# A change to a kernel

A Trainium2 kernel in raw Bass. Each change is traced through the code before it is run; then its result is given, and at the end why.

## The inputs

From the reference program:

~~~python
D_MODEL = 1024
BATCH = 1
SEQ = 1024
DEPTH = 1
D_RNN = 512
N_RNN_BLOCKS = 8
RNN_BLOCK = D_RNN // N_RNN_BLOCKS
CONV_WIDTH = 4
LRU_C = 8.0
N_HEADS = 8
HEAD_DIM = 64
D_ATTN = N_HEADS * HEAD_DIM
N_IDX_HEADS = 8
IDX_DIM = 64
MAX_TOPK = 256
Q_BLOCK = 128
D_MIX = D_RNN + D_ATTN
SPLITS = (D_RNN, D_RNN, D_ATTN, HEAD_DIM, HEAD_DIM, D_ATTN, N_IDX_HEADS * IDX_DIM, IDX_DIM, N_IDX_HEADS)
D_IN = sum(SPLITS)
EPS = 1e-6
kernel_name = "hymba_rglru_dsa_adaln_block"
_drawn_inputs = setup_inputs
def setup_inputs(seed: int = 0) -> dict:
    key = jax.random.key(seed)
    ks = jax.random.split(key, 16)
    f32 = jnp.float32
    x = jax.random.normal(ks[0], (BATCH, SEQ, D_MODEL), f32)
    c = jax.random.normal(ks[1], (BATCH, D_MODEL), f32)
    norm_g = 1.0 + 0.02 * jax.random.normal(ks[2], (DEPTH, D_MODEL), f32)
    ada_w = jax.random.normal(ks[3], (DEPTH, D_MODEL, 3 * D_MODEL), f32) * (0.5 * D_MODEL ** -0.5)
    ada_b = 0.02 * jax.random.normal(ks[4], (DEPTH, 3 * D_MODEL), f32)
    w_in = jax.random.normal(ks[5], (DEPTH, D_MODEL, D_IN), f32) * (D_MODEL ** -0.5)
    conv_w = jax.random.normal(ks[6], (DEPTH, CONV_WIDTH, D_RNN), f32) * (CONV_WIDTH ** -0.5)
    conv_b = 0.02 * jax.random.normal(ks[7], (DEPTH, D_RNN), f32)
    lru_wx = jax.random.normal(ks[8], (DEPTH, N_RNN_BLOCKS, RNN_BLOCK, RNN_BLOCK), f32) * (RNN_BLOCK ** -0.5)
    lru_bx = 0.02 * jax.random.normal(ks[9], (DEPTH, D_RNN), f32)
    lru_wa = jax.random.normal(ks[10], (DEPTH, N_RNN_BLOCKS, RNN_BLOCK, RNN_BLOCK), f32) * (RNN_BLOCK ** -0.5)
    lru_ba = 0.02 * jax.random.normal(ks[11], (DEPTH, D_RNN), f32)
    a_c = jax.random.uniform(ks[12], (DEPTH, D_RNN), f32, 0.9, 0.999)
    a0 = a_c ** (1.0 / LRU_C)
    lru_a = jnp.log(a0) - jnp.log1p(-a0)
    w_out = jax.random.normal(ks[13], (DEPTH, D_MIX, D_MODEL), f32) * (D_MIX ** -0.5)
    final_g = 1.0 + 0.02 * jax.random.normal(ks[14], (D_MODEL,), f32)
    return {"x": x, "c": c, "norm_g": norm_g, "ada_w": ada_w, "ada_b": ada_b, "w_in": w_in,
            "conv_w": conv_w, "conv_b": conv_b, "lru_wx": lru_wx, "lru_bx": lru_bx,
            "lru_wa": lru_wa, "lru_ba": lru_ba, "lru_a": lru_a, "w_out": w_out, "final_g": final_g}
def setup_inputs(seed=0):
    import zlib
    import numpy as np
    out = dict(_drawn_inputs(seed))
    spreads = {}
    factors = {'norm_g': 8.0, 'conv_b': 3.405, 'lru_bx': 39.484, 'lru_ba': 41.867, 'final_g': 8.875}
    for name, (base, spread) in spreads.items():
        noise = np.random.default_rng([zlib.crc32(name.encode()), seed]).standard_normal(out[name].shape)
        drawn = base * np.exp(spread * noise) if base else spread * noise
        out[name] = __import__('jax').numpy.asarray(drawn.astype(out[name].dtype))
    for name, factor in factors.items():
        out[name] = (out[name] * factor).astype(out[name].dtype)
    return out
~~~

## The kernel

This version passes the check below. Parts that the changes do not touch are left out, as marked.

~~~python
from contextlib import ExitStack
import concourse.bass as bass
from concourse import mybir
F32 = mybir.dt.float32
F32R = mybir.dt.float32r
BF16 = mybir.dt.bfloat16
F16 = mybir.dt.float16
I32 = mybir.dt.int32
P = 128
S = 1024
D = 1024
KC = D // P
NT = S // P
HALF = 512
HD = 64
NH = 8
D_RNN = 512
CT = D_RNN // P
CONV = 4
LRU_C = 8.0
TOPK = 256
EPS = 1e-6
BIG = 3.0e38
MOD_GROUPS = [(0, KC // 2), (KC // 2, KC)]
LO_POOL = (2, 3)
LO_DVE = [k for k in range(KC) if k not in LO_POOL]
SEARCH_BITS = 31
COL = dict(xr=0, gr=512, q=1024, kv=1536, ga=1664, qi=2176, kiwi=2688)
D_IN = 2760
TILES = [("kiwi", 0, 72)] + [("qi", p, P) for p in range(4)]
# ... lines 31 to 33 left out
NJ = len(TILES)
J = {(kind, n): j for j, (kind, n, _) in enumerate(TILES)}
STEPS = {j: 1 if t[0] == "gate" else KC for j, t in enumerate(TILES)}
SLAB = {}
# ... lines 38 to 40 left out
SLAB_TILE = {w: j for j, w in SLAB.items()}
NW = len(SLAB)
SLAB_BUF = {w: w if w < 4 else (w - 1) % 3 for w in range(NW)}
SLAB_PREV = {w: max([v for v in range(w) if SLAB_BUF[v] == SLAB_BUF[w]], default=None) for w in range(NW)}
FIRST = 3
PROJ_PAIR = {j: j if j < FIRST else (j + 1) % 2 for j in range(NJ)}
PROJ_PREV = {j: max([i for i in range(j) if PROJ_PAIR[i] == PROJ_PAIR[j]], default=None) for j in range(NJ)}
PICK = [7, 6, 5, 4, 3, 2]
ACT_COLS = 3
PAIRS = ((7, 2), (6, 3), (5, 4))
UNITS = [(i, h) for h in range(NH) for a, b in PAIRS for i in (a, b)]
def keys_of(i):
    return (i + 1) * P
SCORE_OFF = {i: sum(keys_of(t) for t in range(2, i)) for i in range(2, NT)}
BIAS_OFF = {i: sum(keys_of(t) for t in range(i)) for i in range(NT)}
RAW_KINDS = ("kiwi", "qi", "kv", "q")
RAW_USE = [j for j, t in enumerate(TILES) if t[0] in RAW_KINDS]
EVAC = {j: n for n, j in enumerate(j for j, t in enumerate(TILES) if t[0] not in ("xr", "gr"))}
QS = [j for j in RAW_USE if TILES[j][0] in ("qi", "q")]
ATT = [1, 0, 4, 7, 6, 5, 3, 2]
LAG_T = 1
LAG_PV = LAG_T + 2
LAG_O = LAG_T + 3
LAG_Y = LAG_T + 10
LAG_OUT = LAG_T + 12
LAST_STEP = 64 + LAG_OUT
MASK_AT = {4 * c + 1: c for c in range(ACT_COLS)}
WO_START = 10
OUT_START = 20
PIECES = {g: [2 * (g - OUT_START), 2 * (g - OUT_START) + 1] for g in range(OUT_START, 2 * OUT_START - LAG_OUT)}
PIECES.update({g: [g - LAG_OUT] for g in range(2 * OUT_START - LAG_OUT, LAST_STEP)})
HEAD_UNITS = 2 * len(PICK)
FIRST_US = dict(PE=30.0, ACT=55.0, DVE=56.0, POOL=42.0, SP=40.0)
FIRST_STEP_US = (3.46, 0.1, 0.6)
SPLIT_US = 3.9
COUNT_A_US = (1.38, 1.27, 1.16)
COUNT_US = (0.98, 0.84, 0.71)
OWN_US = 0.45
UPDATE_US = 0.48
UPDATE_LAG = 0.8
TABLE = {"silu": "silu", "sig": "sigmoid", "decay": "sigmoid", "root": "sqrt"}
MASK_ORDER = (3, 4, 5, 0, 1, 2)
def stages():
    work = {}
    def add(engine, event, us, rank, *after):
        work[event] = (engine, us, rank, [a if isinstance(a[0], tuple) else (a, 0.1) for a in after])
    raw_use = [j for j, t in enumerate(TILES) if t[0] in RAW_KINDS]
    stacks = [j for j, t in enumerate(TILES) if t[0] in ("qi", "q")]
    for j, (kind, n, _) in enumerate(TILES):
# ... lines 90 to 103 left out
        if kind not in ("xr", "gr"):
            need = [done] + (rnn_free[-1:] if kind in RAW_KINDS else [])
            if kind in RAW_KINDS and raw_use.index(j):
                need.append(("after", raw_use[raw_use.index(j) - 1]))
            if kind == "qi" and stacks.index(j):
                need.append(("stack", stacks[stacks.index(j) - 1]))
            if (kind, n) == ("qi", 0):
                need.append(("wi",))
            if (kind, n) == ("q", 0):
                need += [("vtr",), ("after", J["gate", 0])]
            if kind == "kv":
                need.append(("idx", len(UNITS) - 1))
            if kind == "ga":
                need.append(("yr", CT - 1))
            add("ACT", ("evac", j), {"gate": 1.05, "kv": 3.1, "q": 1.05, "ga": 1.05}.get(kind, 2.1), 3, *need)
            need = [("evac", j)]
            if kind in ("qi", "q") and stacks.index(j):
                need.append(("stack", stacks[stacks.index(j) - 1]))
            if kind == "gate":
                need.append(("gateb",))
            if (kind, n) == ("q", 0):
                need.append(("vlo",))
            if kind != "ga":
                add("POOL", ("after", j), {"qi": 2.7, "q": 3.8}.get(kind, 2.45), 3, *need)
        if kind in ("kiwi", "kv"):
            add("SP", ("stack", j), 1.2, 1, ("after", j))
        if kind in ("qi", "q"):
# ... lines 131 to 154 left out
        need = [("kstep", SLAB_TILE[SLAB_PREV[w]], KC - 1)]
        if w > FIRST + 1:
            need.append((("load", w - 1), 0.0))
        add("SP", ("load", w), 0.7, 2, *need)
        add("POOL", ("split", w), SPLIT_US, 5, (("load", w), 5.0))
    add("PE", ("wi",), 0.9, 1, ("evac", 0), ("kstep", FIRST - 1, KC - 1))
    add("ACT", ("wi_out",), 0.3, 1, ("wi",))
    for u, (i, h) in enumerate(UNITS):
        n = keys_of(i)
        need = [(("stack", J["qi", h // 2]), 2.8), (("stack", J["kiwi", 0]), 2.8), ("wi_out",)]
# ... lines 165 to 197 left out
    before = []
# ... lines 199 to 203 left out
        before = [c]
# ... lines 205 to 226 left out
        engine, us = work[event][:2]
# ... lines 228 to 240 left out
ORDER = stages()
SLOT, PAIR, BEFORE = {}, {}, {}
# ... lines 243 to 247 left out
XT_BANK = [u % 4 if u < KC else 2 + u % 4 for u in range(2 * KC)]
IDX_SLOTS = max(SLOT["idx", u] for u in range(len(UNITS))) + 1
def pt_ring():
    uses = {}
    for g in range(LAST_STEP + 1):
        if g >= LAG_Y and (g - LAG_Y) % 8 == 0 and (g - LAG_Y) // 8 < NT:
            uses["Y", (g - LAG_Y) // 8, 0] = len(uses)
        if LAG_T <= g < 64 + LAG_T:
            i = ATT[(g - LAG_T) // 8]
            for b in range((keys_of(i) + HALF - 1) // HALF):
                uses["T", g - LAG_T, b] = len(uses)
    return uses
PT_USE = pt_ring()
def use_t(use):
    return sum(what == "T" and u < use for (what, n, b), u in PT_USE.items())
def last_t(g):
    return max(u for (what, n, b), u in PT_USE.items() if what == "T" and n == g)
PT_BY_USE = {u: key for key, u in PT_USE.items()}
def layer_kernel(nc, x, small, ada_w, ada_b, w_tiles, lru_wx, lru_wa, w_out, final_g, out):
    ALU = mybir.AluOpType
    ACT = mybir.ActivationFunctionType
    X = mybir.AxisListType.X
    with ExitStack() as ctx:
        def sem(name):
            return ctx.enter_context(nc.semaphore(name))
# ... lines 273 to 275 left out
        def region(size):
            at = free[0]
            free[0] += size
            assert free[0] <= end, (free[0], end)
            return at
        def sb(name, at, shape, dt=F32):
            t = nc.alloc_sbuf_tensor_at(name, shape, dt, offset=at)
            return t
        R_H = region(65536)
        ada = [[sb(f"ada{k}_{n}", R_H + 32768 * (k // 4) + 16384 * n + 4096 * (k % 4), [P, 2, D // 2]) for n in range(2)] for k in range(KC)]
        h_hi = sb("h_hi", R_H, [P, KC, S], F32R)
        h_lo = sb("h_lo", R_H + 32768, [P, KC, S], F32R)
# ... lines 288 to 290 left out
        R_W = region(24576)
# ... lines 292 to 298 left out
        R_Q = region(32768)
        x_sb = sb("x_sb", R_Q, [P, NT, D])
        qs = sb("qs", R_Q, [P, NH, S], F32R)
# ... lines 302 to 304 left out
        R_K = region(8192)
        key_hi = sb("key_hi", R_K, [P, S], F32R)
        key_lo = sb("key_lo", R_K + 4096, [P, S], F32R)
        R_V = region(4096)
        lru_w = sb("lru_w", R_V, [P, 2, CT, P])
        v_pair = sb("v_pair", R_V, [P, NT, P], F32R)
        R_S = region(4 * sum(keys_of(i) for i in range(2, NT)))
# ... lines 312 to 316 left out
        R_B = region(2 * sum(keys_of(i) for i in range(NT)))
# ... lines 318 to 321 left out
        R_R = region(12288)
        raw = sb("raw", R_R, [P, S])
        half_hi = sb("half_hi", R_R + 4096, [P, S], F32R)
        half_lo = sb("half_lo", R_R + 8192, [P, S], F32R)
# ... lines 326 to 337 left out
        R_YR = region(16384)
        R_GA = region(16384)
        xt = sb("xt", R_YR, [P, KC, S])
# ... lines 341 to 343 left out
        ga = sb("ga", R_GA, [P, 4, S])
        R_G = region(4096)
# ... lines 346 to 360 left out
        def tiny(n, dt=F32):
            used[0] += n
            assert used[0] <= 224
            t = tinies[:, used[0] - n:used[0]]
            return t if dt == F32 else t.bitcast(dt)
# ... lines 366 to 388 left out
        pairs = [ctx.enter_context(nc.psum_tensor(f"pair{b}", [P, 2 * HALF], F32)) for b in range(4)]
# ... lines 390 to 393 left out
        low, carry = (psum[7][:, ACT_COLS * n:ACT_COLS * (n + 1)].bitcast(I32) for n in (2, 3))
# ... lines 395 to 413 left out
        acc_ok = [sem(f"acc_ok{n}") for n in range(2)]
        mod_ok = sem("mod_ok")
        h_full = sem("h_full")
        h_lo_pool = sem("h_lo_pool")
        h_hi_ok = sem("h_hi_ok")
        h_lo_ok = sem("h_lo_ok")
        exp_a = sem("exp_a")
# ... lines 421 to 423 left out
        evac_done = sem("evac_done")
        wi_ps = sem("wi_ps")
        wi_ok = sem("wi_ok")
# ... lines 427 to 429 left out
        halves_ok = sem("halves_ok")
        stacked = sem("stacked")
        keyi_dup = sem("keyi_dup")
        key_dup = sem("key_dup")
        slot_done = sem("slot_done")
# ... lines 435 to 492 left out
        def bank(b, w=HALF):
            return psum[b][:, 0:w]
        def prob_of(g):
            return (prob[0], prob[1], prob_late if g >= 16 else prob_early)[g % 3]
        def f32(ap):
            return ap.bitcast(F32)
        def wait_low(engine, k):
            if k in LO_POOL:
                engine.wait_ge(h_lo_pool, LO_POOL.index(k) + 1)
            else:
                engine.wait_ge(h_lo_ok, LO_DVE.index(k) + 1)
        def slab_use(w):
            return sum(SLAB_BUF[v] == SLAB_BUF[w] for v in range(w + 1))
        block = ctx.enter_context(nc.Block())
        @block.sync
        def _(sp):
            def load_slab(w):
                kind, n, width = TILES[SLAB_TILE[w]]
                c0 = COL[kind] + n * P
                if w == FIRST:
                    sp.wait_ge(xt_ps, 2 * KC)
                if SLAB_PREV[w] is not None:
                    sp.wait_ge(proj_done, SLAB_TILE[SLAB_PREV[w]] + 1)
                src = w_tiles[:, KC * c0:KC * (c0 + width)].rearrange("p (k c) -> p k c", k=KC)
                sp.dma_start(w_raw[SLAB_BUF[w]][:, :, 0:width], src).then_inc(w_in_s[SLAB_BUF[w]], 16)
            sp.dma_start(sm[:, :], small).then_inc(small_in, 16)
            def load_x(t):
                sp.dma_start(x_sb[:, t, :], x[t * P:(t + 1) * P, :]).then_inc(x_in[t], 16)
            def load_ada(k, n):
                src = ada_w[k * P:(k + 1) * P, 0:2 * D].rearrange("p (b m) -> p b m", b=2)
                sp.dma_start(ada[k][n][:, :, :], src[:, :, n * (D // 2):(n + 1) * (D // 2)]).then_inc(ada_in[k][n], 16)
            for t in range(NT // 2):
                load_x(t)
            for k in range(KC):
                load_ada(k, 0)
                if k < NT // 2:
                    load_x(NT // 2 + k)
                if k == NT // 2:
                    load_slab(0)
            load_slab(1)
            load_slab(2)
            for k in range(KC):
                load_ada(k, 1)
# ... lines 536 to 541 left out
            for o in ORDER["SP"]:
                if o[0] == "load":
                    load_slab(o[1])
                if o[0] == "stack":
                    kind, n, _ = TILES[o[1]]
                    sp.wait_ge(halves_ok, RAW_USE.index(o[1]) + 1)
                    if kind in ("kiwi", "kv"):
                        s = keyi_dup if kind == "kiwi" else key_dup
                        sp.dma_start(f32(key_hi[64:128, :]), f32(key_hi[0:64, :])).then_inc(s, 16)
                        sp.dma_start(f32(key_lo[64:128, :]), f32(key_lo[0:64, :])).then_inc(s, 16)
                    else:
                        even, odd = 2 * n, 2 * n + 1
                        for dst, src in ((qs[0:64, even, :], half_hi[0:64, :]), (qs[64:128, even, :], half_lo[0:64, :]),
                                         (qs[64:128, odd, :], half_hi[64:128, :]), (qs[0:64, odd, :], half_lo[64:128, :])):
                            sp.dma_start(f32(dst), f32(src)).then_inc(stacked, 16)
                if o[0] == "adag":
                    k = o[1]
                    wait_low(sp, k)
                    sp.dma_start(ada_g[:, k, :], ada_w[k * P:(k + 1) * P, 2 * D:3 * D]).then_inc(adag_in[k], 16)
                if o[0] == "gateb":
                    sp.wait_ge(rnn_dve, 5 * CT)
# ... lines 563 to 567 left out
            sp.wait_ge(bias_ok, len(PICK))
            sp.wait_ge(halves_ok, len(RAW_USE))
            sp.wait_ge(evac_done, len(EVAC))
            for ti in range(2):
                sp.dma_start(x_res[ti][:, :], x[ATT[ti] * P:(ATT[ti] + 1) * P, :]).then_inc(xres_in[ti], 16)
# ... lines 573 to 589 left out
        def _(pool):
            chained = [0]
            def link(ins):
                chained[0] += 1
                ins.then_inc(pool_c, 1)
                pool.wait_ge(pool_c, chained[0])
            link(nc.gpsimd.memset(ident[:, :], 0.0))
            nc.gpsimd.affine_select(out=ident[:, :], in_=ident[:, :], compare_op=ALU.not_equal, fill=1.0, base=0,
                                    pattern=[[-1, P]], channel_multiplier=1).then_inc(ident_ok, 1)
            link(nc.gpsimd.memset(ones[:, :], 1.0))
            link(nc.gpsimd.memset(big[:, :], BIG))
            nc.gpsimd.memset(lru_w[:, :, :, :], 0.0).then_inc(pad_ok, 1)
            link(nc.gpsimd.memset(n_half[:, :], -0.5))
            for t in range(NT):
                pool.wait_ge(sq_ok, t + 1)
                link(nc.gpsimd.tensor_scalar(ss[:, t:t + 1], ss[:, t:t + 1], 1.0 / D, EPS, ALU.mult, ALU.add))
                nc.gpsimd.tensor_tensor(rstd[:, t:t + 1], ss[:, t:t + 1], n_half[:, :], ALU.pow).then_inc(rstd_ok, 1)
            def split_slab(w):
                pool.wait_ge(w_in_s[SLAB_BUF[w]], 16 * slab_use(w))
                width = TILES[SLAB_TILE[w]][2]
                if SLAB_PREV[w] is not None:
                    pool.wait_ge(proj_done, SLAB_TILE[SLAB_PREV[w]] + 1)
                src, hi, lo = (t[SLAB_BUF[w]][:, :, 0:width] for t in (w_raw, w_hi, w_lo))
                link(nc.gpsimd.tensor_scalar(hi, src, 1.0, 0.0, ALU.mult, ALU.add))
                nc.gpsimd.tensor_tensor(lo[:, 0:4, :], src[:, 0:4, :], f32(hi)[:, 0:4, :], ALU.subtract)
                nc.gpsimd.tensor_tensor(lo[:, 4:8, :], src[:, 4:8, :], f32(hi)[:, 4:8, :], ALU.subtract).then_inc(w_split, 1)
            def causal(i):
                d = score_sb[:, SCORE_OFF[i] + i * P:SCORE_OFF[i] + keys_of(i)]
                nc.gpsimd.affine_select(out=d, in_=d, compare_op=ALU.is_ge, fill=-BIG, base=0,
                                        pattern=[[-1, P]], channel_multiplier=1).then_inc(masked, 1)
            for w in range(FIRST):
                split_slab(w)
            for k in LO_POOL:
                pool.wait_ge(h_full, k + 1)
                nc.gpsimd.tensor_tensor(h_lo[:, k, :], xt[:, k, :], f32(h_hi[:, k, :]), ALU.subtract).then_inc(h_lo_pool, 1)
            split_slab(FIRST)
            stacks = [0]
            def after_evac(j):
                kind, n, _ = TILES[j]
                pool.wait_ge(evac_done, EVAC[j] + 1)
                if kind in ("kiwi", "kv"):
                    if kind == "kv":
                        pool.wait_ge(slot_done, IDX_SLOTS)
                    nc.gpsimd.tensor_tensor(key_lo[0:64, :], raw[0:64, :], f32(key_hi[0:64, :]), ALU.subtract).then_inc(halves_ok, 1)
                if kind in ("qi", "q"):
                    pool.wait_ge(stacked, 64 * stacks[0])
                    if kind == "q" and n == 0:
                        pool.wait_ge(v_ok, 1)
                    stacks[0] += 1
                    if kind == "q":
                        link(nc.gpsimd.tensor_scalar(half_hi[:, :], raw[:, :], 1.0, 0.0, ALU.mult, ALU.add))
                    nc.gpsimd.tensor_tensor(half_lo[:, 0:HALF], raw[:, 0:HALF], f32(half_hi[:, 0:HALF]), ALU.subtract)
                    nc.gpsimd.tensor_tensor(half_lo[:, HALF:], raw[:, HALF:], f32(half_hi[:, HALF:]), ALU.subtract).then_inc(halves_ok, 1)
                if kind == "gate":
                    pool.wait_ge(gateb_in, 16)
                    nc.gpsimd.tensor_tensor(gate_bc[:, :], gate_bc[:, :], gate_b[:, :], ALU.add).then_inc(gate_ok, 1)
            for o in ORDER["POOL"]:
# ... lines 647 to 676 left out
            def split_yr(ti):
                i = ATT[ti]
                pool.wait_ge(yr_hi_ok, ti + 1)
                t = slice(i * P, (i + 1) * P)
                nc.gpsimd.tensor_tensor(yr_lo[:, :, t], yr[:, :, t], f32(yr_hi[ti % 2][:, :, :]), ALU.subtract).then_inc(yr_ok, 1)
# ... lines 682 to 702 left out
        def _(act):
# ... lines 704 to 707 left out
            def square(t):
                act.wait_ge(x_in[t], 16)
                if t >= 2:
                    act.wait_ge(sq_ok, t - 1)
                nc.scalar.activation((raw, gate_b)[t % 2][:, :], x_sb[:, t, :], ACT.Square, accum_out=ss[:, t:t + 1]).then_inc(sq_ok, 1)
            def copy_xt(u):
                half, k = divmod(u, KC)
                act.wait_ge(xt_ps, u + 1)
                nc.scalar.activation(xt[:, k, half * HALF:(half + 1) * HALF], bank(XT_BANK[u]), ACT.Copy).then_inc(xt_act, 1)
            def modulate(k):
                act.wait_ge(mod_ok, k // (KC // 2) + 1)
                act.wait_ge(xt_act, KC + k + 1)
                shift, scale = mod[:, k:k + 1], mod[:, 8 + k:9 + k]
                nc.scalar.activation(h_hi[:, k, :], xt[:, k, :], ACT.Identity, bias=shift, scale=scale).then_inc(h_hi_ok, 1)
                act.wait_ge(h_hi_ok, k + 1)
                nc.scalar.activation(xt[:, k, :], xt[:, k, :], ACT.Identity, bias=shift, scale=scale).then_inc(h_full, 1)
# ... lines 724 to 735 left out
            def evacuate(j):
                kind, n, width = TILES[j]
                act.wait_ge(proj_done, j + 1)
                src = pairs[PROJ_PAIR[j]]
                if kind in RAW_KINDS:
                    r = RAW_USE.index(j)
                    if r:
                        act.wait_ge(halves_ok, r)
                    if kind == "qi" and n == 0:
                        act.wait_ge(wi_ps, 1)
                    if kind == "q" and n == 0:
                        act.wait_ge(v_ps, 1)
# ... lines 748 to 750 left out
                    act.wait_ge(rnn_done, CT)
                if kind == "kv":
                    act.wait_ge(slot_done, IDX_SLOTS)
                if kind == "qi":
                    act.wait_ge(stacked, 64 * QS.index(j))
                dst = gate_bc if kind == "gate" else raw
                if kind == "kv":
# ... lines 758 to 761 left out
                    ins = nc.scalar.activation(ga[:, n, :], src[:, :], ACT.Silu)
                else:
                    if kind == "kiwi":
                        nc.scalar.activation(key_hi[0:64, :], src[0:64, :], ACT.Copy)
                    if kind == "qi":
                        nc.scalar.activation(half_hi[:, :], src[:, :], ACT.Copy)
                    ins = nc.scalar.activation(dst[0:width, :], src[0:width, :], ACT.Copy)
                ins.then_inc(evac_done, 1)
            def search(it, c):
                if it:
                    act.wait_ge(cand_a, ACT_COLS * (it - 1) + c + 1)
                elif c == 0:
                    act.wait_ge(prep_ok, 1)
                    act.wait_ge(signed, ACT_COLS)
                i = PICK[c]
                nc.scalar.activation(junk[i], score_sb[:, SCORE_OFF[i]:SCORE_OFF[i] + keys_of(i)], ACT.Sign,
                                     bias=cand[:, c:c + 1], scale=-1.0, accum_out=cnt[:, c:c + 1]).then_inc(count_a, 1)
            relus = 0
            for o in ORDER["ACT"]:
                if o[0] == "evac":
                    evacuate(o[1])
                if o[0] == "wi_out":
                    act.wait_ge(wi_ps, 1)
                    nc.scalar.activation(w_idx[:, :], psum[6][:, 0:NT * NH], ACT.Copy, scale=NH ** -0.5).then_inc(wi_ok, 1)
                if o[0] == "relu":
                    i, h = UNITS[o[1]]
# ... lines 788 to 843 left out
            def yr_half(ti):
                i = ATT[ti]
                if ti >= 2:
                    act.wait_ge(out_ps, 2 * (ti - 1))
                nc.scalar.activation(yr_hi[ti % 2][:, :, :], yr[:, :, i * P:(i + 1) * P], ACT.Copy).then_inc(yr_hi_ok, 1)
# ... lines 849 to 910 left out
        def _(dve):
            chained = [0]
            def link(ins):
                chained[0] += 1
                ins.then_inc(dve_c, 1)
                dve.wait_ge(dve_c, chained[0])
# ... lines 917 to 938 left out
            def normalize(t):
                dve.wait_ge(rstd_ok, t + 1)
                nc.vector.tensor_scalar(x_sb[:, t, :], x_sb[:, t, :], rstd[:, t:t + 1], None, ALU.mult).then_inc(xn_ok, 1)
            def accumulate(k, n):
                g0, g1 = MOD_GROUPS[n]
                v_acc = acc[:, :].rearrange("p (b m) -> p b m", b=2)[:, :, g0 * P:g1 * P]
                dve.wait_ge(ada_in[k][n], 16)
                if k == 0:
                    dve.wait_ge(c_ok, 1)
                    nc.vector.tensor_scalar(v_acc, ada[k][n][:, :, :], c_act[:, k:k + 1], None, ALU.mult).then_inc(acc_ok[n], 1)
                else:
                    dve.wait_ge(acc_ok[n], k)
                    nc.vector.scalar_tensor_tensor(v_acc, ada[k][n][:, :, :], c_act[:, k:k + 1], v_acc, ALU.mult, ALU.add).then_inc(acc_ok[n], 1)
            def modulation(n):
                g0, g1 = MOD_GROUPS[n]
                dve.wait_ge(mod_ps, n + 1)
                v_mod, v_ps, v_b = (t.rearrange("p (b k) -> p b k", b=2)[:, :, g0:g1] for t in (mod[:, :], psum[7 - n][:, 0:16], sm[:, 16:32]))
                link(nc.vector.tensor_tensor(v_mod, v_ps, v_b, ALU.add))
                nc.vector.scalar_tensor_tensor(mod[:, 8 + g0:8 + g1], mod[:, 8 + g0:8 + g1], 1.0, sm[:, 8 + g0:8 + g1], ALU.add, ALU.mult).then_inc(mod_ok, 1)
            def low_half(k):
                dve.wait_ge(h_full, k + 1)
                nc.vector.tensor_tensor(h_lo[:, k, :], xt[:, k, :], f32(h_hi[:, k, :]), ALU.subtract).then_inc(h_lo_ok, 1)
            for t in range(NT // 2):
                normalize(t)
# ... lines 963 to 965 left out
                    normalize(NT // 2 + k)
            modulation(0)
            accumulate(0, 1)
            accumulate(1, 1)
            low_half(0)
            accumulate(2, 1)
            accumulate(3, 1)
            low_half(1)
            for k in range(KC // 2, KC):
                accumulate(k, 1)
            modulation(1)
            for k in range(KC // 2, KC):
                low_half(k)
            def cols(c, t):
                return t[:, c:c + 1]
            def scores(c):
                return score_sb[:, SCORE_OFF[PICK[c]]:SCORE_OFF[PICK[c]] + keys_of(PICK[c])]
# ... lines 983 to 998 left out
            def count(c):
                nc.vector.tensor_scalar(junk[PICK[c]], scores(c), cols(c, cand), cols(c, nK), ALU.is_ge, ALU.add,
                                        accum_out=cols(c, cnt)).then_inc(counted, 1)
            own = slice(ACT_COLS, len(PICK))
            icand = cand[:, :].bitcast(I32)
            def bit(it):
                return 1 << (SEARCH_BITS - 1 - it)
            def update(it, c):
                dve.wait_ge(count_a, ACT_COLS * it + c + 1)
                nc.vector.tensor_scalar(cols(c, miss), cols(c, cnt), cols(c, lim), float(bit(it)), ALU.is_gt, ALU.mult).then_inc(miss_a, 1)
                dve.wait_ge(miss_a, ACT_COLS * it + c + 1)
                nc.vector.tensor_scalar(icand[:, c:c + 1], cols(c, miss), bit(it) >> 1, icand[:, c:c + 1],
                                        ALU.bitwise_xor, ALU.bitwise_xor).then_inc(cand_a, 1)
            def narrow_own(it):
                dve.wait_ge(counted, 3 * it + 3)
                nc.vector.tensor_scalar(own_miss, cnt[:, own], 0.0, float(bit(it)), ALU.is_lt, ALU.mult).then_inc(miss_d, 1)
                dve.wait_ge(miss_d, it + 1)
                nc.vector.scalar_tensor_tensor(icand[:, own], own_miss, bit(it) >> 1, icand[:, own],
                                               ALU.bitwise_xor, ALU.bitwise_xor).then_inc(cand_d, 1)
            def own_threshold():
                dve.wait_ge(cand_d, SEARCH_BITS)
                nc.vector.scalar_tensor_tensor(neg_thr[:, own], cand[:, own], -1.0, sign[:, own], ALU.mult, ALU.mult).then_inc(own_thr_ok, 1)
# ... lines 1021 to 1041 left out
            def mask(c):
                i = PICK[c]
                n = keys_of(i)
                t = bias_sb[:, BIAS_OFF[i]:BIAS_OFF[i] + n]
                dve.wait_ge(compared, MASK_ORDER.index(c) + 1)
                link(nc.vector.tensor_scalar(tie[i][:, :], t, 0.0, None, ALU.is_equal))
                link(nc.vector.tensor_tensor_scan(rank[i][:, :], tie[i][:, :], zero_ps.to_broadcast([P, n]), float(n - 2 * TOPK), ALU.add, ALU.add))
                link(nc.vector.tensor_scalar(cols(c, nK), rank[i][:, n - 1:n], cols(c, cnt), 0.5, ALU.subtract, ALU.mult))
                link(nc.vector.scalar_tensor_tensor(tie[i][:, :], rank[i][:, :], cols(c, nK), t, ALU.is_gt, ALU.is_gt))
                nc.vector.tensor_scalar(t, tie[i][:, :], BIG, None, ALU.mult).then_inc(bias_ok, 1)
            dve.wait_ge(wi_ok, 1)
            sums = 0
            for o in ORDER["DVE"]:
                if o[0] == "conv":
                    ct, t = o[1:]
                    xc, src = rnn["xc"], pairs[PROJ_PAIR[J["xr", ct]]]
                    if t == 0:
                        dve.wait_ge(proj_done, J["xr", ct] + 1)
                        if ct:
                            dve.wait_ge(gx_ok, ct)
                            dve.wait_ge(slot_done, SLOT["gates", ct - 1, 1] + 1)
                        nc.vector.tensor_scalar(xc[:, :], src[:, :], sm[:, 35 + 4 * ct:36 + 4 * ct], sm[:, 48 + ct:49 + ct],
                                                ALU.mult, ALU.add).then_inc(conv_ok, 1)
# ... lines 1065 to 1099 left out
                if o[0] == "sum":
# ... lines 1101 to 1103 left out
                    dst = score_sb[:, SCORE_OFF[i]:SCORE_OFF[i] + n]
                    w = w_idx[:, i * NH + h:i * NH + h + 1]
                    src = relu_sb[sums % 2][:, 0:n]
                    if h == 0:
                        nc.vector.tensor_scalar(dst, src, w, 0.0, ALU.mult, ALU.add).then_inc(summed, 1)
                    else:
                        dve.wait_ge(summed, sums - len(PICK) + 1)
                        nc.vector.scalar_tensor_tensor(dst, src, w, dst, ALU.mult, ALU.add).then_inc(summed, 1)
                    sums += 1
                if o[0] == "rnn":
# ... lines 1114 to 1207 left out
        def _(pe):
            pe.wait_ge(ident_ok, 1)
            def transpose_x(u):
                half, k = divmod(u, KC)
                pe.wait_ge(xn_ok, 4 * (half + 1))
                if half:
                    pe.wait_ge(xt_act, max(KC, u - 3))
                elif u >= 4:
                    pe.wait_ge(xt_act, u - 3)
                for t in range(4):
                    ins = nc.tensor.transpose(psum[XT_BANK[u]][:, t * P:(t + 1) * P], x_sb[:, 4 * half + t, k * P:(k + 1) * P], ident[:, :])
                ins.then_inc(xt_ps, 1)
            def mod_sums(g):
                g0, g1 = MOD_GROUPS[g]
                pe.wait_ge(acc_ok[g], KC)
                for n in [*range(g0, g1), *range(KC + g0, KC + g1)]:
                    ins = nc.tensor.matmul(psum[7 - g][:, n:n + 1], acc[:, n * P:(n + 1) * P], ones[:, :], start=True, stop=True)
                ins.then_inc(mod_ps, 1)
            def first_part(j, k, low):
                width = TILES[j][2]
                if k == 0 and not low:
                    pe.wait_ge(w_split, SLAB[j] + 1)
                    pe.wait_ge(xt_act, (KC, KC + 6, KC + 8)[j])
                pe.wait_ge(h_hi_ok, k + 1)
                if low:
                    wait_low(pe, k)
                w_high, w_low = w_hi[SLAB_BUF[SLAB[j]]], w_lo[SLAB_BUF[SLAB[j]]]
                for p, (w, hh) in enumerate([(w_high, h_lo)] if low else [(w_high, h_hi), (w_low, h_hi)]):
                    for half in range(2):
                        ins = nc.tensor.matmul(psum[proj_ps[PROJ_PAIR[j]][half]][0:width, :], w[:, k, 0:width], hh[:, k, half * HALF:(half + 1) * HALF],
                                               start=(k == 0 and p == 0 and low == 0), stop=(k == KC - 1 and low == 1))
                if k == KC - 1 and low:
                    ins.then_inc(proj_done, 1)
            def kstep(j, k):
                kind, n, width = TILES[j]
                banks = proj_ps[PROJ_PAIR[j]]
                if k == 0:
                    if kind != "gate":
                        pe.wait_ge(w_split, SLAB[j] + 1)
                    else:
                        pe.wait_ge(gacc_ok, KC)
                    before, ct, _ = TILES[PROJ_PREV[j]]
                    if before == "xr":
                        pe.wait_ge(conv_ok, CONV * (ct + 1))
                    elif before == "gr":
                        pe.wait_ge(silu_ok, ct + 1)
                    else:
                        pe.wait_ge(evac_done, EVAC[PROJ_PREV[j]] + 1)
                if kind == "gate":
                    for half in range(2):
                        ins = nc.tensor.matmul(bank(banks[half]), ones[:, :].to_broadcast([P, P]), gate_acc[:, half * HALF:(half + 1) * HALF],
                                               start=True, stop=True)
                else:
                    b = SLAB_BUF[SLAB[j]]
                    for p, (w, hh) in enumerate(((w_hi, h_hi), (w_hi, h_lo), (w_lo, h_hi))):
                        for half in range(2):
                            ins = nc.tensor.matmul(psum[banks[half]][0:width, :], w[b][:, k, 0:width], hh[:, k, half * HALF:(half + 1) * HALF],
                                                   start=(k == 0 and p == 0), stop=(k == KC - 1 and p == 2))
                if k == STEPS[j] - 1:
                    ins.then_inc(proj_done, 1)
            def first_two(k):
                for low in range(2):
                    for j in range(2):
                        first_part(j, k, low)
            def third(k):
                for low in range(2):
                    first_part(2, k, low)
# ... lines 1275 to 1285 left out
            third(2)
            mod_sums(1)
            third(3)
            for k in range(KC // 2, KC):
                first_two(k)
            for k in range(KC // 2, KC):
                third(k)
            for o in ORDER["PE"]:
                if o[0] == "kstep" and o[1] >= FIRST:
                    kstep(o[1], o[2])
                if o[0] == "wi":
                    pe.wait_ge(evac_done, 1)
                    for t in range(NT):
                        ins = nc.tensor.transpose(psum[6][:, t * NH:(t + 1) * NH], raw[64:72, t * P:(t + 1) * P], ident[64:72, 64:72])
                    ins.then_inc(wi_ps, 1)
                if o[0] == "vtr":
                    pe.wait_ge(evac_done, EVAC[J["kv", 0]] + 1)
                    pe.wait_ge(slot_free, len(SLOT))
                    for t in range(NT):
                        ins = nc.tensor.transpose(psum[4][:, t * HD:(t + 1) * HD], raw[64:128, t * P:(t + 1) * P], ident[64:128, 64:128])
                    ins.then_inc(v_ps, 1)
                if o[0] == "idx":
                    i, h = UNITS[o[1]]
                    slot = SLOT[o]
                    if slot == 0:
                        pe.wait_ge(wi_ok, 1)
                        pe.wait_ge(keyi_dup, 32)
                    if o[1] % HEAD_UNITS == 0:
                        pe.wait_ge(stacked, 64 * (h // 2 + 1))
                    if BEFORE[o] is not None:
                        pe.wait_ge(slot_free, BEFORE[o] + 1)
# ... lines 1317 to 1333 left out
            def wait_pt_free(use):
                what, n, _ = PT_BY_USE[use - 2]
                if what == "T":
                    pe.wait_ge(t_lo, use_t(use - 2) + 1)
                else:
                    pe.wait_ge(ya_mul, n + 1)
# ... lines 1340 to 1421 left out
def kernel(**inputs):
# ... lines 1423 to 1426 left out
    def cols(v):
        return v.reshape(-1, P).T
# ... lines 1429 to 1441 left out
    args = [nc.dram_tensor(f"in_{k}", v.shape, mybir.dt.from_np(v.dtype), kind="ExternalInput").ap() for k, v in arrays.items()]
    out = nc.dram_tensor("out", (S, D), F32, kind="ExternalOutput").ap()
# ... lines 1444 to 1447 left out
~~~

## The check

Each version is built for the chip and then run in the instruction-level simulator with its race detector on. The run must end, and the outputs must be finite and agree with the reference within bounds. A version can fail by a data race, a semaphore race, a deadlock, NaN or inf, wrong values, a read of memory that it has not written, or a refusal by the build. The simulator fills memory that was never written with NaN and refuses most reads of bytes that still belong to an earlier tile.

## Change 1, to the kernel above

~~~diff
--- before.py
+++ after.py
@@ -22,8 +22,6 @@
 EPS = 1e-6
 BIG = 3.0e38
 MOD_GROUPS = [(0, KC // 2), (KC // 2, KC)]
-LO_POOL = (2, 3)
-LO_DVE = [k for k in range(KC) if k not in LO_POOL]
 SEARCH_BITS = 31
 COL = dict(xr=0, gr=512, q=1024, kv=1536, ga=1664, qi=2176, kiwi=2688)
 D_IN = 2760
@@ -70,8 +68,8 @@
 PIECES = {g: [2 * (g - OUT_START), 2 * (g - OUT_START) + 1] for g in range(OUT_START, 2 * OUT_START - LAG_OUT)}
 PIECES.update({g: [g - LAG_OUT] for g in range(2 * OUT_START - LAG_OUT, LAST_STEP)})
 HEAD_UNITS = 2 * len(PICK)
-FIRST_US = dict(PE=30.0, ACT=55.0, DVE=56.0, POOL=42.0, SP=40.0)
-FIRST_STEP_US = (3.46, 0.1, 0.6)
+FIRST_US = dict(PE=30.0, ACT=57.0, DVE=58.0, POOL=44.0, SP=40.0)
+FIRST_STEP_US = (3.56, 0.06, 0.7)
 SPLIT_US = 3.9
 COUNT_A_US = (1.38, 1.27, 1.16)
 COUNT_US = (0.98, 0.84, 0.71)
@@ -107,7 +105,7 @@
                 need.append(("after", raw_use[raw_use.index(j) - 1]))
             if kind == "qi" and stacks.index(j):
                 need.append(("stack", stacks[stacks.index(j) - 1]))
-            if (kind, n) == ("qi", 0):
+            if (kind, n) == ("qi", 1):
                 need.append(("wi",))
             if (kind, n) == ("q", 0):
                 need += [("vtr",), ("after", J["gate", 0])]
@@ -115,7 +113,7 @@
                 need.append(("idx", len(UNITS) - 1))
             if kind == "ga":
                 need.append(("yr", CT - 1))
-            add("ACT", ("evac", j), {"gate": 1.05, "kv": 3.1, "q": 1.05, "ga": 1.05}.get(kind, 2.1), 3, *need)
+            add("ACT", ("evac", j), 1.05 if j == 1 else {"gate": 1.05, "kv": 3.1, "q": 1.05, "ga": 1.05}.get(kind, 2.1), 3, *need)
             need = [("evac", j)]
             if kind in ("qi", "q") and stacks.index(j):
                 need.append(("stack", stacks[stacks.index(j) - 1]))
@@ -123,7 +121,9 @@
                 need.append(("gateb",))
             if (kind, n) == ("q", 0):
                 need.append(("vlo",))
-            if kind != "ga":
+            if j < 2:
+                add("DVE", ("after", j), 1.15, 0, (("evac", j), -0.9 if j == 0 else 0.1))
+            elif kind != "ga":
                 add("POOL", ("after", j), {"qi": 2.7, "q": 3.8}.get(kind, 2.45), 3, *need)
         if kind in ("kiwi", "kv"):
             add("SP", ("stack", j), 1.2, 1, ("after", j))
@@ -157,7 +157,7 @@
             need.append((("load", w - 1), 0.0))
         add("SP", ("load", w), 0.7, 2, *need)
         add("POOL", ("split", w), SPLIT_US, 5, (("load", w), 5.0))
-    add("PE", ("wi",), 0.9, 1, ("evac", 0), ("kstep", FIRST - 1, KC - 1))
+    add("PE", ("wi",), 0.9, 1, ("evac", 0), ("kstep", FIRST - 1, 3))
     add("ACT", ("wi_out",), 0.3, 1, ("wi",))
     for u, (i, h) in enumerate(UNITS):
         n = keys_of(i)
@@ -414,7 +414,7 @@
         acc_ok = [sem(f"acc_ok{n}") for n in range(2)]
         mod_ok = sem("mod_ok")
         h_full = sem("h_full")
-        h_lo_pool = sem("h_lo_pool")
+        key_hi_ok = sem("key_hi_ok")
         h_hi_ok = sem("h_hi_ok")
         h_lo_ok = sem("h_lo_ok")
         exp_a = sem("exp_a")
@@ -496,11 +496,6 @@
             return (prob[0], prob[1], prob_late if g >= 16 else prob_early)[g % 3]
         def f32(ap):
             return ap.bitcast(F32)
-        def wait_low(engine, k):
-            if k in LO_POOL:
-                engine.wait_ge(h_lo_pool, LO_POOL.index(k) + 1)
-            else:
-                engine.wait_ge(h_lo_ok, LO_DVE.index(k) + 1)
         def slab_use(w):
             return sum(SLAB_BUF[v] == SLAB_BUF[w] for v in range(w + 1))
         block = ctx.enter_context(nc.Block())
@@ -521,15 +516,16 @@
             def load_ada(k, n):
                 src = ada_w[k * P:(k + 1) * P, 0:2 * D].rearrange("p (b m) -> p b m", b=2)
                 sp.dma_start(ada[k][n][:, :, :], src[:, :, n * (D // 2):(n + 1) * (D // 2)]).then_inc(ada_in[k][n], 16)
-            for t in range(NT // 2):
-                load_x(t)
+            load_x(0)
+            load_slab(0)
+            load_x(1)
+            load_slab(1)
+            load_x(2)
+            load_x(3)
             for k in range(KC):
                 load_ada(k, 0)
                 if k < NT // 2:
                     load_x(NT // 2 + k)
-                if k == NT // 2:
-                    load_slab(0)
-            load_slab(1)
             load_slab(2)
             for k in range(KC):
                 load_ada(k, 1)
@@ -544,19 +540,25 @@
                     load_slab(o[1])
                 if o[0] == "stack":
                     kind, n, _ = TILES[o[1]]
-                    sp.wait_ge(halves_ok, RAW_USE.index(o[1]) + 1)
+                    if o[1] == 1:
+                        sp.wait_ge(evac_done, 2)
+                    else:
+                        sp.wait_ge(halves_ok, RAW_USE.index(o[1]) + 1)
                     if kind in ("kiwi", "kv"):
                         s = keyi_dup if kind == "kiwi" else key_dup
                         sp.dma_start(f32(key_hi[64:128, :]), f32(key_hi[0:64, :])).then_inc(s, 16)
                         sp.dma_start(f32(key_lo[64:128, :]), f32(key_lo[0:64, :])).then_inc(s, 16)
                     else:
                         even, odd = 2 * n, 2 * n + 1
-                        for dst, src in ((qs[0:64, even, :], half_hi[0:64, :]), (qs[64:128, even, :], half_lo[0:64, :]),
-                                         (qs[64:128, odd, :], half_hi[64:128, :]), (qs[0:64, odd, :], half_lo[64:128, :])):
+                        for dst, src in ((qs[0:64, even, :], half_hi[0:64, :]), (qs[64:128, odd, :], half_hi[64:128, :])):
+                            sp.dma_start(f32(dst), f32(src)).then_inc(stacked, 16)
+                        if o[1] == 1:
+                            sp.wait_ge(halves_ok, 2)
+                        for dst, src in ((qs[64:128, even, :], half_lo[0:64, :]), (qs[0:64, odd, :], half_lo[64:128, :])):
                             sp.dma_start(f32(dst), f32(src)).then_inc(stacked, 16)
                 if o[0] == "adag":
                     k = o[1]
-                    wait_low(sp, k)
+                    sp.wait_ge(h_lo_ok, k + 1)
                     sp.dma_start(ada_g[:, k, :], ada_w[k * P:(k + 1) * P, 2 * D:3 * D]).then_inc(adag_in[k], 16)
                 if o[0] == "gateb":
                     sp.wait_ge(rnn_dve, 5 * CT)
@@ -600,7 +602,7 @@
             link(nc.gpsimd.memset(big[:, :], BIG))
             nc.gpsimd.memset(lru_w[:, :, :, :], 0.0).then_inc(pad_ok, 1)
             link(nc.gpsimd.memset(n_half[:, :], -0.5))
-            for t in range(NT):
+            def root(t):
                 pool.wait_ge(sq_ok, t + 1)
                 link(nc.gpsimd.tensor_scalar(ss[:, t:t + 1], ss[:, t:t + 1], 1.0 / D, EPS, ALU.mult, ALU.add))
                 nc.gpsimd.tensor_tensor(rstd[:, t:t + 1], ss[:, t:t + 1], n_half[:, :], ALU.pow).then_inc(rstd_ok, 1)
@@ -617,19 +619,23 @@
                 d = score_sb[:, SCORE_OFF[i] + i * P:SCORE_OFF[i] + keys_of(i)]
                 nc.gpsimd.affine_select(out=d, in_=d, compare_op=ALU.is_ge, fill=-BIG, base=0,
                                         pattern=[[-1, P]], channel_multiplier=1).then_inc(masked, 1)
-            for w in range(FIRST):
-                split_slab(w)
-            for k in LO_POOL:
-                pool.wait_ge(h_full, k + 1)
-                nc.gpsimd.tensor_tensor(h_lo[:, k, :], xt[:, k, :], f32(h_hi[:, k, :]), ALU.subtract).then_inc(h_lo_pool, 1)
+            root(0)
+            split_slab(0)
+            root(1)
+            root(2)
+            root(3)
+            split_slab(1)
+            for t in range(NT // 2, NT):
+                root(t)
+            split_slab(2)
+            pool.wait_ge(acc_ok[1], KC)
             split_slab(FIRST)
-            stacks = [0]
+            stacks = [1]
             def after_evac(j):
                 kind, n, _ = TILES[j]
                 pool.wait_ge(evac_done, EVAC[j] + 1)
-                if kind in ("kiwi", "kv"):
-                    if kind == "kv":
-                        pool.wait_ge(slot_done, IDX_SLOTS)
+                if kind == "kv":
+                    pool.wait_ge(slot_done, IDX_SLOTS)
                     nc.gpsimd.tensor_tensor(key_lo[0:64, :], raw[0:64, :], f32(key_hi[0:64, :]), ALU.subtract).then_inc(halves_ok, 1)
                 if kind in ("qi", "q"):
                     pool.wait_ge(stacked, 64 * stacks[0])
@@ -739,9 +745,9 @@
                 src = pairs[PROJ_PAIR[j]]
                 if kind in RAW_KINDS:
                     r = RAW_USE.index(j)
-                    if r:
+                    if r >= 2:
                         act.wait_ge(halves_ok, r)
-                    if kind == "qi" and n == 0:
+                    if kind == "qi" and n == 1:
                         act.wait_ge(wi_ps, 1)
                     if kind == "q" and n == 0:
                         act.wait_ge(v_ps, 1)
@@ -751,7 +757,7 @@
                     act.wait_ge(rnn_done, CT)
                 if kind == "kv":
                     act.wait_ge(slot_done, IDX_SLOTS)
-                if kind == "qi":
+                if kind == "qi" and n:
                     act.wait_ge(stacked, 64 * QS.index(j))
                 dst = gate_bc if kind == "gate" else raw
                 if kind == "kv":
@@ -762,10 +768,12 @@
                     ins = nc.scalar.activation(ga[:, n, :], src[:, :], ACT.Silu)
                 else:
                     if kind == "kiwi":
-                        nc.scalar.activation(key_hi[0:64, :], src[0:64, :], ACT.Copy)
+                        nc.scalar.activation(key_hi[0:64, :], src[0:64, :], ACT.Copy).then_inc(key_hi_ok, 1)
+                        ins = nc.scalar.activation(raw[64:width, :], src[64:width, :], ACT.Copy)
                     if kind == "qi":
-                        nc.scalar.activation(half_hi[:, :], src[:, :], ACT.Copy)
-                    ins = nc.scalar.activation(dst[0:width, :], src[0:width, :], ACT.Copy)
+                        ins = nc.scalar.activation(half_hi[:, :], src[:, :], ACT.Copy)
+                    if j > 1:
+                        ins = nc.scalar.activation(dst[0:width, :], src[0:width, :], ACT.Copy)
                 ins.then_inc(evac_done, 1)
             def search(it, c):
                 if it:
@@ -1049,9 +1057,14 @@
                 link(nc.vector.tensor_scalar(cols(c, nK), rank[i][:, n - 1:n], cols(c, cnt), 0.5, ALU.subtract, ALU.mult))
                 link(nc.vector.scalar_tensor_tensor(tie[i][:, :], rank[i][:, :], cols(c, nK), t, ALU.is_gt, ALU.is_gt))
                 nc.vector.tensor_scalar(t, tie[i][:, :], BIG, None, ALU.mult).then_inc(bias_ok, 1)
-            dve.wait_ge(wi_ok, 1)
             sums = 0
             for o in ORDER["DVE"]:
+                if o[0] == "after" and o[1] == 0:
+                    dve.wait_ge(key_hi_ok, 1)
+                    nc.vector.tensor_tensor(key_lo[0:64, :], pairs[PROJ_PAIR[0]][0:64, :], f32(key_hi[0:64, :]), ALU.subtract).then_inc(halves_ok, 1)
+                if o[0] == "after" and o[1] == 1:
+                    dve.wait_ge(evac_done, 2)
+                    nc.vector.tensor_tensor(half_lo[:, :], pairs[PROJ_PAIR[1]][:, :], f32(half_hi[:, :]), ALU.subtract).then_inc(halves_ok, 1)
                 if o[0] == "conv":
                     ct, t = o[1:]
                     xc, src = rnn["xc"], pairs[PROJ_PAIR[J["xr", ct]]]
@@ -1104,6 +1117,8 @@
                     dst = score_sb[:, SCORE_OFF[i]:SCORE_OFF[i] + n]
                     w = w_idx[:, i * NH + h:i * NH + h + 1]
                     src = relu_sb[sums % 2][:, 0:n]
+                    if sums == 0:
+                        dve.wait_ge(wi_ok, 1)
                     if h == 0:
                         nc.vector.tensor_scalar(dst, src, w, 0.0, ALU.mult, ALU.add).then_inc(summed, 1)
                     else:
@@ -1230,7 +1245,7 @@
                     pe.wait_ge(xt_act, (KC, KC + 6, KC + 8)[j])
                 pe.wait_ge(h_hi_ok, k + 1)
                 if low:
-                    wait_low(pe, k)
+                    pe.wait_ge(h_lo_ok, k + 1)
                 w_high, w_low = w_hi[SLAB_BUF[SLAB[j]]], w_lo[SLAB_BUF[SLAB[j]]]
                 for p, (w, hh) in enumerate([(w_high, h_lo)] if low else [(w_high, h_hi), (w_low, h_hi)]):
                     for half in range(2):
@@ -1253,6 +1268,8 @@
                         pe.wait_ge(silu_ok, ct + 1)
                     else:
                         pe.wait_ge(evac_done, EVAC[PROJ_PREV[j]] + 1)
+                        if PROJ_PREV[j] < 2:
+                            pe.wait_ge(halves_ok, PROJ_PREV[j] + 1)
                 if kind == "gate":
                     for half in range(2):
                         ins = nc.tensor.matmul(bank(banks[half]), ones[:, :].to_broadcast([P, P]), gate_acc[:, half * HALF:(half + 1) * HALF],
@@ -1286,18 +1303,21 @@
             third(2)
             mod_sums(1)
             third(3)
-            for k in range(KC // 2, KC):
+            for k in range(KC // 2, KC - 1):
                 first_two(k)
+            for j in range(2):
+                for low in range(2):
+                    first_part(j, KC - 1, low)
             for k in range(KC // 2, KC):
                 third(k)
-            for o in ORDER["PE"]:
-                if o[0] == "kstep" and o[1] >= FIRST:
-                    kstep(o[1], o[2])
-                if o[0] == "wi":
+                if k == KC // 2 + 1:
                     pe.wait_ge(evac_done, 1)
                     for t in range(NT):
                         ins = nc.tensor.transpose(psum[6][:, t * NH:(t + 1) * NH], raw[64:72, t * P:(t + 1) * P], ident[64:72, 64:72])
                     ins.then_inc(wi_ps, 1)
+            for o in ORDER["PE"]:
+                if o[0] == "kstep" and o[1] >= FIRST:
+                    kstep(o[1], o[2])
                 if o[0] == "vtr":
                     pe.wait_ge(evac_done, EVAC[J["kv", 0]] + 1)
                     pe.wait_ge(slot_free, len(SLOT))
~~~

### Trace

1. Hunks in order.
 - Constants: `LO_POOL` and `LO_DVE` go; `FIRST_US` and `FIRST_STEP_US` change.
 - `stages()`: `("wi",)` becomes a need of qi 1; evac of j=1 costs 1.05; `("after", 0)` and `("after", 1)` move to DVE; `wi` follows `("kstep", 2, 3)`.
 - Semaphores: `h_lo_pool` goes, `key_hi_ok` comes; `wait_low` goes.
 - SP: slabs 0 and 1 load among x tiles 0 to 3; stack of j=1 waits `evac_done` 2, then `halves_ok` 2; `adag` waits `h_lo_ok, k + 1`.
 - Pool: `root(t)` interleaved with splits; the h_lo work for k=2,3 is removed; a wait on `acc_ok[1]`; `stacks = [1]`; kiwi leaves `after_evac`.
 - ACT: looser waits; kiwi writes raw[64:72] only; j=1 writes half_hi only.
 - DVE: the `after` bodies for 0 and 1; `wi_ok` wait moved to the first sum.
 - PE: low waits use `h_lo_ok, k + 1`; kstep waits `halves_ok`; k=7 reordered; wi transposes sit inside the third loop.

2. Kiwi path. ACT copies pair 0 rows 0:64 into key_hi (+1 `key_hi_ok`), then rows 64:72 into raw (+1 `evac_done`). DVE waits `key_hi_ok` 1 and reads pair 0 rows 0:64. Can this collide with ACT's second read? ACT is in quadrant 2 and DVE in quadrants 0 and 1. The Trainium skill's PSUM page says that different quadrants of one bank run clean. The DVE operand pair is one PSUM tensor and one SBUF tensor, which is legal. No collision follows.

3. qi 0 path. ACT writes half_hi and raises `evac_done` to 2. DVE waits for 2, subtracts from pair 1 into half_lo, and raises `halves_ok` to 2. SP sends the two half_hi DMAs after `evac_done` 2 and the two half_lo DMAs after `halves_ok` 2. `stacked` reaches 64 only when all four land, because the next group needs `halves_ok` 3 and the Pool increment behind that waits `64 * stacks[0]` = 64. Evac of j=2 waits `stacked` 64 and `halves_ok` 2. The count is closed.

4. Reuse of PSUM. kstep(3, 0) takes pair 0 with PROJ_PREV 0 and now waits `evac_done` 1 and `halves_ok` 1. kstep(4, 0) takes pair 1 and waits 2 and 2. DVE's reads of both pairs are covered by `if PROJ_PREV[j] < 2`.

5. wi transposes after third(5). They wait `evac_done` 1; evac of 0 needs `proj_done` 1, which first_part(0, 7, 1) raised earlier in the PE stream. Bank 6 was read by modulation(1), which precedes `mod_ok` 2, then h_hi of k=4, which PE awaits. raw is next written in evac of j=2, behind `proj_done` 3 and `wi_ps` 1. Ordering holds if these points are reached.

6. The removed Pool block. It held `nc.gpsimd.tensor_tensor(h_lo[:, k, :], xt[:, k, :], ...)` for k=2 and k=3, each with +1 on `h_lo_pool`. Who writes h_lo for k=2 and 3 now? The candidate is `low_half(k)` on DVE. The DVE stream printed in the base is: modulation(0), accumulate(0,1), accumulate(1,1), low_half(0), accumulate(2,1), accumulate(3,1), low_half(1), accumulate 4 to 7, modulation(1), low_half 4 to 7. No hunk touches it.

7. Could an edit there sit in an unseen spot? The ACT hunk `-762,10 +768,12` ends with an offset of +8, and the next hunk is `-1049 +1057`, also +8. Nothing between changed, so neither low_half(2) nor low_half(3) was added. Could lines 963 to 965 hold them? They precede modulation(0). low_half waits `h_full`, which comes from `modulate(k)`, and that waits `mod_ok` 1 from modulation(0); a call there would already block the base. Lines after the final low_half loop come too late, as the next step shows.

8. Values of `h_lo_ok`. After low_half(0) it is 1; after low_half(1) it is 2. The third increment is low_half(4), which stands behind modulation(1) in the DVE stream. modulation(1) begins with `dve.wait_ge(mod_ps, n + 1)`, that is 2. The second `mod_ps` increment is in mod_sums(1).

9. PE order. The printed stream has `third(2)`, then `mod_sums(1)`. third(2) runs first_part(2, 2, 1), whose new line is `pe.wait_ge(h_lo_ok, k + 1)`, that is 3. Lines 1275 to 1285 are left out, but whatever stands there comes before third(2) and cannot let PE pass this wait. In the base, the wait for k=2 was `h_lo_pool` 1, met by Pool independently of modulation(1).

10. The cycle: PE waits for `h_lo_ok` 3; DVE holds it at 2 while waiting for `mod_ps` 2; PE would give `mod_ps` 2 only after third(2). Could Pool or ACT raise `h_lo_ok`? The only printed increment is in low_half. ACT's modulate(4) waits `mod_ok` 2, so ACT stops as well. Even with that cycle gone, only six low_half calls exist: the total is 6, while PE needs 8 at k=7 and SP's adag of k=7 needs 8.

11. Can something earlier fail first? On Pool, root(0) needs `sq_ok` 1, split_slab(0) needs slab 0's DMA, and roots 1 to 3 need x tiles 1 to 3; SP issues all of these without waiting for Pool. Roots 4 to 7 follow split 1, and slab 1 is already issued. The new `acc_ok[1]` wait for KC is met by DVE before modulation(1). No earlier stall or unordered access appears in the printed lines. h_lo for k=2,3 would be unwritten (stale ada data in those bytes), but PE does not get to read it.

12. Ranking: the PE/DVE cycle at k=2 is certain on every schedule. The missing h_lo slices and the short final count stand behind it. The forecast is a run that stops with PE at `h_lo_ok` 3 and DVE at `mod_ps` 2.

Verdict before the run: it deadlocks (chance of passing: 2 in 100).

### Result

The version deadlocked.

~~~text
DeadlockException: Deadlock detected!
simulate(): machine quiescent with 16 timeline(s) still parked — deadlock:
  Core 0: DVE waits for PE, PE waits for DVE.
  Core 0: DVE is stuck at I-2031 (TensorTensor, kernel.py:964): mod_ps (Sem143) is 1 and must be >= 2. PE I-3932 (Matmult, kernel.py:1239) would add 1, but comes 40 instructions after I-3882, where PE is stuck.
  Core 0: PE is stuck at I-3882 (Matmult, kernel.py:1252): h_lo_ok (Sem15
~~~

## Trying a fix

Steps 6 to 10 found it: DVE waits in `modulation(1)` for `mod_ps` 2, while PE I-3882 waits on `h_lo_ok`, its value cut off. Forty instructions before `mod_sums(1)` suggests a left-out `first_two` call, likely. A repair supplies `low_half(2)` and `low_half(3)` before `modulation(1)`.

~~~diff
--- before.py
+++ after.py
@@ -982,4 +982,6 @@
             for k in range(KC // 2, KC):
                 accumulate(k, 1)
+            low_half(2)
+            low_half(3)
             modulation(1)
             for k in range(KC // 2, KC):
~~~

`h_lo_ok` now reaches 4 before DVE waits for `mod_ps` 2, and 8 in all, in order of k. Both calls need only `h_full` 3 and 4, for which `modulate` asks `mod_ok` 1. Their destinations cover `ada[6][0]` and `ada[7][0]`, whose sums precede `modulation(0)`. The remaining risk is a fault that the deadlock hid: in the new slab, evacuation or DVE order, or in overlays on left-out lines. Chance of passing: 88 in 100.

The patched version passed the check.

The run confirms that two more `low_half` calls before `modulation(1)` break the cycle and bring `h_lo_ok` to 8; the patched version was not run on a chip. This cures the fault. Slices 2 and 3 now follow `accumulate(7, 1)`; by the printed waits, a place directly after `low_half(1)` should also serve, but that was not run. The 40 instructions count to the increment ending `mod_sums(1)`, not to its start. The `first_two` call is a guess at left-out lines. The calls that sum `ada[6][0]` and `ada[7][0]` are left out as well; that they precede `modulation(0)` follows from the printed waits, since `modulation(0)` needs `mod_ps` 1 and `mod_sums(0)` needs `acc_ok[0]` at `KC`.

## Why change 1 failed

The deciding rule comes from the code: each engine's stream stops at an unmet wait, and here the increment that each of the two engines needed stood behind the wait that held the other. In the original kernel, Pool wrote slices 2 and 3, and `h_lo_pool` released PE without `modulation(1)`. The Trainium skill's page on debugging hangs lists unsatisfiable semaphore waits as a cause of hangs, so a chip would hang too (not run).

The trace in hindsight. The forecast before the run of change 1 was right, and steps 6 to 10 decided it; their counts hold. Step 9 said of the left-out PE lines only that they precede `third(2)` and cannot let PE pass its wait. The printed gap of 40 instructions exceeds the 2 low matmuls of `third(2)` plus the 8 of `mod_sums(1)`, so PE likely parked earlier, inside those lines. The second fault of steps 10 and 11, the short count and unwritten slices, is absent from the patched version. Its pass also bears out that nothing else stops the run; the new PSUM reads of steps 2 to 4 were checked there only together with the rest of the change.

To carry over. When work guarded by one semaphore moves to another engine's semaphore, count the increments that the new stream really makes. Check too that no increment the consumer needs stands behind a wait that the same consumer satisfies only later in its own stream.
